# A change to a kernel

A Trainium2 kernel in Tile. Each change is traced through the code before it is run; then its result is given, and at the end why.

## The inputs

From the reference program:

~~~python
D_MODEL = 1024
BATCH = 1
SEQ = 512
DEPTH = 1
GRID_W = 64
CTX_LEN = 256
HEAD_DIM = 128
N_Q_HEADS = 4
N_KV_HEADS = 2
Q_PER_KV = N_Q_HEADS // N_KV_HEADS
ATTN_WIDTH = N_Q_HEADS * HEAD_DIM
KV_WIDTH = N_KV_HEADS * HEAD_DIM
AXIS_DIM = HEAD_DIM // 2
ROPE_THETA = 10000.0
Q_BLOCK = 128
CONV_WIDTH = D_MODEL - ATTN_WIDTH
CONV_K = 3
MIX_WIDTH = ATTN_WIDTH + CONV_WIDTH
Q_END = ATTN_WIDTH
K_END = Q_END + KV_WIDTH
KV_END = K_END + KV_WIDTH
CB_END = KV_END + CONV_WIDTH
CC_END = CB_END + CONV_WIDTH
IN_COLS = CC_END + CONV_WIDTH
N_EXPERTS = 32
TOP_K = 4
D_FF = D_MODEL
SWIGLU_LIMIT = 7.0
SWIGLU_ALPHA = 1.702
MOE_BLOCK = 128
N_MOD = 6
NORM_EPS = 1e-6
kernel_name = "hybrid_conv_gqa_moe_prefix_dit_block"
_first_inputs = setup_inputs
_narrow_inputs = setup_inputs
~~~

The reference program's inputs, by name, type and shape:

~~~text
x: float32 [1, 512, 1024]
c: float32 [1, 1024]
ctx: float32 [1, 256, 1024]
c_ctx: float32 [1024]
w_ada: float32 [1, 1024, 6144]
b_ada: float32 [1, 6144]
g_norm1: float32 [1, 1024]
g_norm2: float32 [1, 1024]
w_in: float32 [1, 1024, 2560]
g_q: float32 [1, 128]
g_k: float32 [1, 128]
w_conv: float32 [1, 3, 512]
w_out: float32 [1, 1024, 1024]
w_router: float32 [1, 1024, 32]
b_router: float32 [1, 32]
w_gate_up: float32 [1, 32, 1024, 2048]
b_gate_up: float32 [1, 32, 2048]
w_down: float32 [1, 32, 1024, 1024]
b_down: float32 [1, 32, 1024]
g_final: float32 [1024]
~~~

## The kernel

This version passes the check below. Parts that the changes do not touch are left out, as marked.

~~~python
from contextlib import ExitStack
import numpy as np
import concourse.bass as bass
import concourse.tile as tile
from concourse import mybir
from concourse._compat import with_exitstack
import concourse._compat as _compat
def _warn_once_fixed(msg, *args, **kwargs):
    kwargs.pop("level", None)
_compat.warn_once_per_call_stack = _warn_once_fixed
_compat.log.warn_once_per_call_stack = _warn_once_fixed
try:
    bass.log.warn_once_per_call_stack = _warn_once_fixed
except Exception:
    pass
F32 = mybir.dt.float32
F32R = mybir.dt.float32r
BF16 = mybir.dt.bfloat16
I32 = mybir.dt.int32
U32 = mybir.dt.uint32
AF = mybir.ActivationFunctionType
OP = mybir.AluOpType
AX = mybir.AxisListType
PSUM = bass.MemoryType.PSUM
DRAM = bass.MemoryType.DRAM
ENG = mybir.EngineType
P = 128
D = 1024
KC = D // P
SEQ = 512
NT = SEQ // P
CTX = 256
NC_T = CTX // P
HD = 128
NQ = 4
NKV = 2
NK = (SEQ + CTX) // P
E = 32
TOPK = 4
NOV = 16
LIN = 8.0
EPS = 1e-6
LIMIT = 7.0
ALPHA = 1.702
SCALE = HD ** -0.5
RING = 3
RING2 = 4
RING3 = 1
ROWS_AT = 13
ON_POOL = (6, 8, 10, 12)
BIAS_AT = (26, 37, 41)
HL = 6
PLAN = ("a0 a1 ctx a2 a3 a4 a5 a6 a7 kv0 xa kv1 xb small q0 r0 r1 q1 r2 r3 cc0 cc1 r4 r5 cx0 r6 r7 r8 cx1 r9 r10 r11 cb0 "
        "r12 r13 r14 cb1 r15 w01 w00 w11 w10")
SPREAD = {9: 3, 10: 5}
SPREAD_END = {6: 0, 7: 1, 8: 2, 9: 4, 10: 6, 11: 7}
SAFE = "the value is built on chip from counts and stays in the range"
def raw_ap(t, offset, dims):
    return bass.AP(tensor=t.tensor, offset=t.offset + offset, ap=dims)
@with_exitstack
def dit_block(ctx, tc, x, c, cx, c_ctx, w_ada, b_ada, g_norm1, g_norm2, w_in, g_q, g_k, w_conv, w_out,
# ... lines 62 to 64 left out
    V, S, G, T, DQ = nc.vector, nc.scalar, nc.gpsimd, nc.tensor, nc.sync
    cst = ctx.enter_context(tc.tile_pool(name="cst", bufs=1))
    ringp = ctx.enter_context(tc.tile_pool(name="ring", bufs=RING))
    hlp = ctx.enter_context(tc.tile_pool(name="hl", bufs=HL))
    xp = ctx.enter_context(tc.tile_pool(name="xp", bufs=1))
    psA = ctx.enter_context(tc.tile_pool(name="psA", bufs=1, space=PSUM))
    psT = ctx.enter_context(tc.tile_pool(name="psT", bufs=1, space=PSUM))
    dram = ctx.enter_context(tc.tile_pool(name="dram", bufs=1, space=DRAM))
    ctx.enter_context(tc.manual_schedule())
    def pair(tag):
        return psA.tile([P, 2, 512], F32, name=tag)
    def bank(tag=None):
        state["bank"] += 1
        return psT.tile([P, 512], F32, name=tag or "TV"[state["bank"] % 2])
    def flat(ap):
        return ap.rearrange("p a b -> p (a b)")
    plan, chunks = [], {}
    state = {"next": 0, "ring": [ringp] * RING, "slot": 0, "bank": 0, "summed": False, "late": 0}
    def add(key, ap, shape):
        plan.append((key, ap, shape))
    def fetch():
        i = state["next"]
        if i >= len(plan):
            return
        key, ap, shape = plan[i]
        if key[0] == "sum" and not state["summed"]:
            state["late"] += 1
            return
        state["next"] += 1
        if callable(ap):
            ap()
            fetch()
            return
        pool = state["ring"][state["slot"] % len(state["ring"])]
        state["slot"] += 1
        t = pool.tile([P, 2048], F32, name="raw")
        if key[0] == "sum":
            ap = ACC[ap * P:(ap + 1) * P, :]
        if key[0] == "rows":
            ap = H2[ap * 2 * P:(ap + 1) * 2 * P, :].rearrange("(t p) d -> p t d", p=P)
        DQ.dma_start(t[:, 0:shape[0]] if len(shape) == 1 else t.rearrange("p (a b) -> p a b", a=shape[0]), ap)
        chunks[key] = t
    def split(key, into=None, eng=V):
        t = chunks.pop(key)
        res = []
        for h in range(2):
            src = t[:, h * 1024:(h + 1) * 1024]
            if into is None:
                hi = hlp.tile([P, 1024], F32R, name="hi")
                lo = hlp.tile([P, 1024], F32R, name="lo")
            else:
                hi, lo = into[:, 2 * h, :], into[:, 2 * h + 1, :]
            S.activation(hi, src, AF.Copy)
            eng.tensor_sub(lo, src, hi)
            res.append((hi, lo))
        fetch()
        return res
    def mm3(o, lh, ll, rh, rl, start, stop):
        T.matmul(o, lh, rh, start=start, stop=False)
        T.matmul(o, lh, rl, start=False, stop=False)
        T.matmul(o, ll, rh, start=False, stop=stop)
    ident = cst.tile([P, P], F32)
    iota = cst.tile([P, P], F32)
    rank = cst.tile([P, NT, E], F32)
    tokp1 = cst.tile([P, NT], F32)
    p513 = cst.tile([P, 1], F32)
    ones_bf = cst.tile([P, P], BF16)
    ones_f = cst.tile([P, P], F32)
    spread = cst.tile([E, 2 * E + 2], F32)
    Ej = cst.tile([P, NT * TOPK, E], F32)
    rk = cst.tile([P, NT * TOPK], F32)
    gates = cst.tile([P, NT * TOPK], F32)
    Mk = cst.tile([P, NT, E], BF16)
    mcol = cst.tile([P, 16], F32)
    front, early = ExitStack(), ExitStack()
    ep = early.enter_context(tc.tile_pool(name="ep", bufs=1, side="right"))
    fp = front.enter_context(tc.tile_pool(name="fp", bufs=1))
    t4 = front.enter_context(tc.tile_pool(name="t4", bufs=3))
    crows = fp.tile([16, P], F32, name="crows", tag="oh")
    DQ.dma_start(crows[0:8, :], c.rearrange("b (k n) -> (b k) n", n=P))
    S.dma_start(crows[8:16, :], c_ctx.rearrange("(k n) -> k n", n=P))
    rows = fp.tile([64, P], F32, name="rows")
    S.dma_start(rows[0:8, :], g_norm1.rearrange("b (k n) -> (b k) n", n=P))
    S.dma_start(rows[8:24, :], raw_ap(b_ada, 0, [[P, 16], [1, P]]))
    S.dma_start(rows[24:36, :], raw_ap(w_conv, 0, [[P, 12], [1, P]]))
    S.dma_start(rows[36:44, :], g_norm2.rearrange("b (k n) -> (b k) n", n=P))
    ada_w, inp, F2 = 6 * D, w_in.shape[2], 2 * D
    xs = {}
    rg = ep.tile([P, 768], F32, name="rg")
    rope_t = rg[:, 0:512].rearrange("p (t c a f) -> p t c a f", t=NT, c=2, a=2)
    gqk = rg[:, 512:768].rearrange("p (a d) -> p a d", a=2)
    wr = fp.tile([P, KC, E], F32)
    br = fp.tile([P, E], F32)
    def load_ctx():
        t = fp.tile([P, NC_T, D], F32, name="ctx_t", tag="s8a")
        xs["ctx"] = t
        for i in range(NC_T):
            DQ.dma_start(t[:, i, :], cx[0, i * P:(i + 1) * P, :])
    def load_x(i0):
        if i0 == 0:
            xs["x"] = fp.tile([P, NT, D], F32, name="x_t", tag="s16x")
        for i in range(i0, i0 + 2):
            DQ.dma_start(xs["x"][:, i, :], x[0, i * P:(i + 1) * P, :])
    def load_small():
        DQ.dma_start(rg[:, 0:512], rope.rearrange("p t c a f -> p (t c a f)"))
        DQ.dma_start(gqk[:, 0, :], raw_ap(g_q, 0, [[0, P], [1, P]]))
        DQ.dma_start(gqk[:, 1, :], raw_ap(g_k, 0, [[0, P], [1, P]]))
        DQ.dma_start(wr, raw_ap(w_router, 0, [[E, P], [P * E, KC], [1, E]]))
        DQ.dma_start(br, raw_ap(b_router, 0, [[0, P], [1, E]]))
    def add_in(name, col, h):
        add((name, h), raw_ap(w_in, h * 4 * P * inp + col, [[inp, P], [P * inp, 4], [1, 512]]), [4, 512])
    def add_rest(*ids):
        for i in ids:
            hf, k = divmod(i, KC)
            add(("rest", i), raw_ap(w_ada, k * P * ada_w + 2048 + hf * 2048, [[ada_w, P], [1, 2048]]), [2048])
    def add_wo(n, h):
        add(("wo", n, h), raw_ap(w_out, h * 4 * P * D + n * 512, [[D, P], [P * D, 4], [1, 512]]), [4, 512])
    cols_of = {"kv": 512, "q": 0, "cc": 1536, "cx": 2048, "cb": 1024}
    for item in PLAN.split():
        if item in ("ctx", "xa", "xb", "small"):
            add(item, {"ctx": load_ctx, "xa": lambda: load_x(0), "xb": lambda: load_x(2), "small": load_small}[item],
                None)
        elif item[0] == "a":
            k = int(item[1:])
            add(("ada", k), raw_ap(w_ada, k * P * ada_w, [[ada_w, P], [1, 2048]]), [2048])
        elif item[0] == "r":
            add_rest(int(item[1:]))
        elif item[0] == "w":
            add_wo(int(item[1]), int(item[2]))
        else:
            add_in(item[:-1], cols_of[item[:-1]], int(item[-1]))
    def add_rows(e, s):
        i = e * 12 + s - ROWS_AT
        if i in (0, 1):
            add(("rows", i), i, [2, D])
    for e in range(E):
        for h in range(2):
            for j in range(4):
                add(("gu", e, h, j),
                    raw_ap(w_gate_up, e * D * F2 + (j // 2) * 4 * P * F2 + (j % 2) * D + h * 512,
                           [[F2, P], [P * F2, 4], [1, 512]]), [4, 512])
                add_rows(e, 4 * h + j)
        for j in range(4):
            add(("dn", e, j), raw_ap(w_down, e * D * D + j * 2 * P * D, [[D, P], [P * D, 2], [1, D]]), [2, D])
            add_rows(e, 8 + j)
    add("gain", raw_ap(g_final, 0, [[0, P], [1, D]]), [D])
    for t in range(NT):
        add(("sum", t), t, [D])
    for _ in range(RING):
        fetch()
    warm = fp.tile([P, 1], F32)
    V.memset(warm, 0.0)
    S.activation(warm, warm, AF.Sigmoid)
    jp = t4.tile([P, P], I32, name="jp", tag="t4")
    G.iota(jp, pattern=[[1, P]], base=0, channel_multiplier=-1)
    V.tensor_scalar(ident, jp, 0.0, None, op0=OP.is_equal)
    tp = bank()
    T.transpose(tp[:, 0:16], crows, ident[0:16, 0:16])
    upper = fp.tile([P, P], BF16)
    V.tensor_scalar(upper, jp, 0.0, None, op0=OP.is_gt)
    V.memset(spread, 1.0)
    V.tensor_scalar(spread[:, 0:E], jp[0:E, 0:E], 0.0, None, op0=OP.is_gt)
    V.tensor_scalar(spread[:, E:2 * E], jp[0:E, 0:E], 0.0, None, op0=OP.is_equal)
    G.iota(iota, pattern=[[1, P]], base=0, channel_multiplier=0, allow_small_or_imprecise_dtypes=True)
    G.iota(tokp1, pattern=[[P, NT]], base=1, channel_multiplier=1, allow_small_or_imprecise_dtypes=True)
    G.iota(p513, pattern=[[0, 1]], base=SEQ + 1, channel_multiplier=1, allow_small_or_imprecise_dtypes=True)
    G.memset(ones_bf, 1.0)
    G.memset(ones_f, 1.0)
    def rnorm(name, ssq, n, width):
        hx = fp.tile([P, n], F32, name=name + "_h")
        y = fp.tile([P, n], F32, name=name + "_r")
        t = fp.tile([P, n], F32, name=name + "_t")
        newton(y, hx, t, ssq, n, width)
        return y
    def newton(*args):
        for _ in newton_steps(*args):
            pass
    def newton_steps(y, hx, t, ssq, n, width):
        V.tensor_scalar(hx, ssq, -0.5 / width, -0.5 * EPS, op0=OP.mult, op1=OP.add)
        yield
        V.tensor_scalar(t.bitcast(I32), hx.bitcast(I32), 1, None, op0=OP.logical_shift_right)
        yield
        V.tensor_scalar(y.bitcast(I32), t.bitcast(I32), -1.0, float(0x5F3759DF + 0x3FC00000), op0=OP.mult, op1=OP.add)
        yield
        for _ in range(3):
            if n == 1:
                V.scalar_tensor_tensor(t, y, hx, y, op0=OP.mult, op1=OP.mult)
            else:
                V.tensor_mul(t, y, y)
                yield
                V.tensor_mul(t, t, hx)
            yield
            V.scalar_tensor_tensor(y, t, 1.5, y, op0=OP.add, op1=OP.mult)
            yield
    ccol = fp.tile([P, 16], F32)
    V.tensor_copy(ccol, tp[:, 0:16])
    sg = fp.tile([P, 16], F32)
    S.activation(sg, ccol, AF.Sigmoid)
    sl = fp.tile([P, 2, KC], F32)
    V.tensor_mul(flat(sl), ccol, sg)
    c4 = fp.tile([P, KC, 4], F32R, name="c4", tag="e0")
    c4f = fp.tile([P, KC, 4], F32, name="c4f", tag="e1")
    slp = sl.rearrange("p a k -> p k a")
    V.tensor_copy(c4[:, :, 0:2], slp)
    V.tensor_sub(c4[:, :, 2:4], slp, c4[:, :, 0:2])
    G.memset(c4f, 0.0)
    G.tensor_copy(c4f[:, :, 0:2], slp)
    ssq = {"c": fp.tile([P, NC_T], F32, name="ssq_c"), "x": fp.tile([P, NT], F32, name="ssq_x")}
    def square(key, src, i):
        j = t4.tile([P, D], F32, name="t4")
        S.activation(j, src[:, i, :], AF.Square, accum_out=ssq[key][:, i:i + 1])
    ad = [pair("S"), pair("J")]
    for k in range(KC):
        raw = chunks.pop(("ada", k))
        def whole(h):
            for n in range(2):
                T.matmul(ad[h][0:4, n, :], c4f[:, k, :], raw[:, h * 1024 + n * 512:h * 1024 + n * 512 + 512],
                         start=k == 0, stop=k == KC - 1)
        if k == 3:
            whole(0)
        else:
            hi = hlp.tile([P, 1024], F32R, name="hi")
            lo = hlp.tile([P, 1024], F32R, name="lo")
            S.activation(hi, raw[:, 0:1024], AF.Copy)
            V.tensor_sub(lo, raw[:, 0:1024], hi)
        whole(1)
        if k != 3:
            for w, last in ((hi, False), (lo, True)):
                for n in range(2):
                    T.matmul(ad[0][0:4, n, :], c4[:, k, :], w[:, n * 512:(n + 1) * 512],
                             start=(k == 0 and not last), stop=(k == KC - 1 and last))
        fetch()
        if k == 3:
# ... lines 298 to 304 left out
            cols = fp.tile([P, 44], F32)
            V.tensor_copy(cols, tp[:, 0:44])
    ctxt = xs["ctx"]
    mod4 = ep.tile([4, 2 * D], F32, name="mod4", tag="s8d")
# ... lines 309 to 314 left out
    m4 = fp.tile([P, 16, 4], F32)
    V.tensor_copy(flat(m4), tp[:, 0:64])
    mod = fp.tile([P, 2, 16], F32)
# ... lines 318 to 321 left out
    hT = [(fp, ep)[i].tile([P, KC, SEQ], F32R, name=f"hT{i}", tag=f"s16h{i}") for i in range(2)]
    hcT = [ep.tile([P, KC, CTX], F32R, name=f"hcT{i}", tag=("s8b", "s8d")[i]) for i in range(2)]
    vrow = ep.tile([P, NK, 256], F32, name="vrow")
    def turn(src, n, cond, dst, k0):
        w = n * P
        per = 512 // w
        p_ = bank()
        h32 = t4.tile([P, 512], F32, name="t4")
# ... lines 330 to 340 left out
    def proj_rows(tag, hs, toks, w, between=None):
        a = pair(tag)
        for k in range(KC):
            hi, lo = w[k // 2]
            sl_ = slice((k % 2) * 512, (k % 2) * 512 + 512)
            for n, t in enumerate(toks):
                ts_ = slice(t * P, (t + 1) * P)
                mm3(a[:, n, :], hs[0][:, k, ts_], hs[1][:, k, ts_], hi[:, sl_], lo[:, sl_], k == 0, k == KC - 1)
            if between:
                between(k)
        return a
    tabs = {}
    def make_tabs(g):
        t_ = fp.tile([P, 2, NT, P], F32, name="tabs", tag=f"mix{1 - g}")
        for cs in range(2):
            for t in range(NT):
                G.tensor_tensor(t_[:, cs, t, :].rearrange("p (h d f) -> p h d f", h=2, d=2),
                                gqk[:, g, :].rearrange("p (h d f) -> p h d f", h=2, d=2),
                                rope_t[:, t, cs, :, None, :].to_broadcast([P, 2, 2, 32]), op=OP.mult)
        tabs[g] = t_
    ssk = fp.tile([P, NK * NKV], F32)
    ssqh = fp.tile([P, NT * NQ], F32)
    def head_ss(dst, a, lo_, nh):
        sq = t4.tile([P, 2, nh, HD], F32, name="t4")
        S.activation(sq.rearrange("p a h d -> p a (h d)"), a[:, :, lo_:lo_ + nh * HD], AF.Square)
        V.tensor_reduce(dst, sq.rearrange("p a h d -> p (a h) d"), axis=AX.X, op=OP.add)
    def rope_pair(dst, a, lo_, nh, g, t0):
        src = a[:, :, lo_:lo_ + nh * HD]
        ca = t4.tile([P, 2, nh * HD], F32, name="t4")
        sb = t4.tile([P, 2, nh * HD], F32, name="t4")
        for dst_, cs in ((ca, 0), (sb, 1)):
            V.tensor_tensor(dst_.rearrange("p a (h d) -> p a h d", h=nh), src.rearrange("p a (h d) -> p a h d", h=nh),
                            tabs[g][:, cs, t0:t0 + 2, None, :].to_broadcast([P, 2, nh, HD]), op=OP.mult)
        cv = ca.rearrange("p a (h d f) -> p (a h) d f", d=2, f=32)
        sv = sb.rearrange("p a (h d f) -> p (a h) d f", d=2, f=32)
        dv = dst.rearrange("p a (h d f) -> p (a h) d f", d=2, f=32)
        V.tensor_sub(dv[:, :, 0, :], cv[:, :, 0, :], sv[:, :, 1, :])
        V.tensor_add(dv[:, :, 1, :], cv[:, :, 1, :], sv[:, :, 0, :])
    def kv_out(a, t0):
        kd = krow[:, t0:t0 + 2, :]
        if t0 < NT:
            rope_pair(kd, a, 0, NKV, 1, t0)
        else:
            V.tensor_tensor(kd.rearrange("p a (h d) -> p a h d", h=NKV),
                            a[:, :, 0:256].rearrange("p a (h d) -> p a h d", h=NKV),
                            gqk[:, 1, None, None, :].to_broadcast([P, 2, NKV, HD]), op=OP.mult)
        S.activation(vrow[:, t0:t0 + 2, :], a[:, :, 256:512], AF.Copy)
        head_ss(ssk[:, t0 * NKV:(t0 + 2) * NKV], a, 0, NKV)
    def k_norm():
        r = rnorm("rk", ssk, NK * NKV, HD)
        k3 = krow.rearrange("p a (h d) -> p (a h) d", h=NKV)
        V.tensor_tensor(k3, k3, r[:, :, None].to_broadcast([P, NK * NKV, HD]), op=OP.mult)
    def q_out(a, t0):
        rope_pair(qrow[:, t0:t0 + 2, :], a, 0, NQ, 0, t0)
        head_ss(ssqh[:, t0 * NQ:(t0 + 2) * NQ], a, 0, NQ)
    def rest(*ids):
        for i in ids:
            hf, k = divmod(i, KC)
            t = chunks.pop(("rest", i))
            v = acc[:, hf * 2048:(hf + 1) * 2048]
            if i < 8:
                V.scalar_tensor_tensor(v, t, sl[:, 0, k:k + 1], v, op0=OP.mult, op1=OP.add)
            else:
                S.activation(t, t, AF.Copy, scale=sl[:, 0, k:k + 1])
                G.tensor_add(v, v, t)
            fetch()
# ... lines 407 to 421 left out
    AHEAD = 2
    def turn_ahead(k):
        if 0 <= k < KC:
            turn(xt, NT, 0, hT, k)
# ... lines 426 to 428 left out
    krow = ep.tile([P, NK, 256], F32, name="krow", tag="s8b")
    kv_out(a, NT)
    a = a2
    acc = fp.tile([P, 4 * D], F32, name="acc", tag="s16x")
    G.memset(acc, 0.0)
    DQ.dma_start(acc[0:1, :], raw_ap(b_ada, 2 * D, [[4 * D, 1], [1, 4 * D]]))
    make_tabs(0)
    rest(0, 1)
# ... lines 437 to 440 left out
    qrow = fp.tile([P, NT, 512], F32, name="qrow", tag="s8a")
# ... lines 442 to 449 left out
    qk = ep.tile([P, NQ * SEQ + NKV * NK * P], F32, name="qk")
    qT = qk[:, 0:4 * SEQ].rearrange("p (h t) -> p h t", h=NQ)
    kT = qk[:, 4 * SEQ:4 * SEQ + 2 * NK * P].rearrange("p (h t) -> p h t", h=NKV)
    ccf = ep.tile([P, 4, SEQ], F32, name="ccf", tag="s8d")
    ccs, cvl, yx = None, None, None
    def turn_k(t0):
        p_ = bank()
        for h in range(NKV):
            for i in range(2):
                T.transpose(p_[:, (2 * h + i) * P:(2 * h + i + 1) * P], krow[:, t0 + i, h * HD:(h + 1) * HD], ident)
        S.activation(kT[:, :, t0 * P:(t0 + 2) * P], p_.rearrange("p (h t) -> p h t", h=NKV), AF.Copy)
    def turn_q(t):
        p_ = bank()
        for h in range(NQ):
            T.transpose(p_[:, h * P:(h + 1) * P], qrow[:, t, h * HD:(h + 1) * HD], ident)
        S.activation(qT[:, :, t * P:(t + 1) * P], p_.rearrange("p (h t) -> p h t", h=NQ), AF.Copy)
    jobs = {}
    def conv_job(w, m):
        if m % 2 == 0:
            jobs["J"] = pair("J")
        o = jobs["J"][:, m % 2, :]
        for k in range(KC):
            hi, lo = w[k // 2]
            sl_ = slice((k % 2) * 512 + m * P, (k % 2) * 512 + (m + 1) * P)
            mm3(o, hi[:, sl_], lo[:, sl_], hT[0][:, k, :], hT[1][:, k, :], k == 0, k == KC - 1)
        return o
    def conv(m):
        u, y = ccf[:, m, :], yx[:, m // 2, m % 2 * 512:m % 2 * 512 + 512]
        cw = [cols[:, 24 + 4 * j + m:25 + 4 * j + m] for j in range(3)]
        S.activation(y, u, AF.Copy, scale=cw[1])
        V.scalar_tensor_tensor(y[:, 1:], u[:, :SEQ - 1], cw[0], y[:, 1:], op0=OP.mult, op1=OP.add)
        V.scalar_tensor_tensor(y[:, :SEQ - 1], u[:, 1:], cw[2], y[:, :SEQ - 1], op0=OP.mult, op1=OP.add)
    def gated(o, m):
        y = yx[:, m // 2, m % 2 * 512:m % 2 * 512 + 512]
        V.tensor_mul(y, o, y)
        S.activation(ccs[:, m, :], y, AF.Copy)
        V.tensor_sub(cvl[:, m, :], y, ccs[:, m, :])
    units = [(h, t) for t in range(NT) for h in range(NQ)]
    prob, stat, PT, mix, pv = {}, {}, {}, {}, {}
    def scores(u):
        h, t = units[u]
        av = flat(pair("S"))
        T.matmul(av[:, 0:512], qT[:, h, t * P:(t + 1) * P], kT[:, h // 2, 0:512], start=True, stop=True)
        T.matmul(av[:, 512:768], qT[:, h, t * P:(t + 1) * P], kT[:, h // 2, 512:768], start=True, stop=True)
        st = t4.tile([P, 4], F32, name="st", tag="st")
        V.tensor_reduce(st[:, 0:1], av[:, 0:768], axis=AX.X, op=OP.max)
        i = t * NQ + h
        V.tensor_scalar(st[:, 2:3], st[:, 0:1], rq[:, i:i + 1], -1.0, op0=OP.mult, op1=OP.mult)
        pr = ep.tile([P, 768], F32, name="pr", tag="rg")
        S.activation(pr, av[:, 0:768], AF.Exp, bias=st[:, 2:3], scale=rq[:, i:i + 1], accum_out=st[:, 3:4])
        prob[u], stat[u] = pr, st
    def norm_p(u):
        st, pr = stat.pop(u), prob[u]
        V.reciprocal(st[:, 3:4], st[:, 3:4])
        S.activation(pr, pr, AF.Copy, scale=st[:, 3:4])
    def turn_p(u):
        pr = prob.pop(u)
        p_ = flat(pair("R"))
        for i in range(NK):
            T.transpose(p_[:, i * P:(i + 1) * P], pr[:, i * P:(i + 1) * P], ident)
        PT[u] = xp.tile([P, NK, P], F32, name="PT", tag=("xh", "xl")[u % 2])
        S.activation(flat(PT[u]), p_[:, 0:768], AF.Copy)
    def values(u):
        h, t = units[u]
        pt = PT.pop(u)
        if h == 0:
            pv[t] = bank("V")
        for i in range(NK):
            T.matmul(pv[t][:, h * P:(h + 1) * P], vrow[:, i, (h // 2) * HD:(h // 2 + 1) * HD], pt[:, i, :],
                     start=i == 0, stop=i == NK - 1)
        if h == NQ - 1:
            p_ = pv.pop(t)
            mix[t] = fp.tile([P, 2, NQ * P], F32R, name="mix", tag=f"mix{t % 2}")
            S.activation(mix[t][:, 0, :], p_, AF.Copy)
            V.tensor_sub(mix[t][:, 1, :], p_, mix[t][:, 0, :])
    def spread_rows(i):
        d = acc[:, i * 512:(i + 1) * 512]
        p_ = bank("T")
        T.matmul(p_, ones_f, d, start=True, stop=True)
        S.activation(d, p_, AF.Copy)
    gt1, sh2, sc2, gt2 = (acc[:, i * D:(i + 1) * D] for i in range(4))
    crow = fp.tile([P, E], F32, name="crow", tag="e1")
    ssw = fp.tile([P, E], F32, name="ssw", tag="e0")
    def router_consts(part):
        p_ = bank("T")
        if part:
            T.matmul(p_[:, 0:E], ones_f, ssw, start=True, stop=True)
            V.tensor_add(crow, p_[:, 0:E], br)
            return
        for i in range(16):
            T.matmul(p_[:, 32 * i:32 * i + 32], acc[:, D + i * P:D + (i + 1) * P], ones_f[:, 0:32], start=True, stop=True)
        V.tensor_copy(mcol, p_[:, 0:512:32])
        V.scalar_tensor_tensor(mcol[:, 8:16], mcol[:, 8:16], 1.0, cols[:, 36:44], op0=OP.add, op1=OP.mult)
        sw = t4.tile([P, KC, E], F32, name="t4")
        V.tensor_tensor(sw, wr, mcol[:, 0:8, None].to_broadcast([P, KC, E]), op=OP.mult)
        V.tensor_reduce(ssw, sw.rearrange("p k e -> p e k"), axis=AX.X, op=OP.add)
        V.tensor_tensor(wr, wr, mcol[:, 8:16, None].to_broadcast([P, KC, E]), op=OP.mult)
    def out_job(t, o, n, part):
        ts_ = slice(t * P, (t + 1) * P)
        for k in (range(4, 8), range(4))[part]:
            hi, lo = wo[n][k // 4][k // 2 % 2]
            sl_ = slice((k % 2) * 512, (k % 2) * 512 + 512)
            if k < NQ:
                lh, ll = mix[t][:, 0, k * P:(k + 1) * P], mix[t][:, 1, k * P:(k + 1) * P]
            else:
                lh, ll = ccs[:, k - NQ, ts_], cvl[:, k - NQ, ts_]
            mm3(o[:, n, :], lh, ll, hi[:, sl_], lo[:, sl_], k == 4, k == 3)
    ss2 = fp.tile([P, NT, 2], F32)
    def residual(n, t, o):
        xv = x1[:, t, n * 512:(n + 1) * 512]
        tm = t4.tile([P, 512], F32, name="t4")
        V.tensor_tensor(tm, o[:, n, :], gt1[:, n * 512:(n + 1) * 512], op=OP.mult)
        V.tensor_add(xv, xv, tm)
    def square2(n, t):
        j = t4.tile([P, 512], F32, name="t4")
        S.activation(j, x1[:, t, n * 512:(n + 1) * 512], AF.Square, accum_out=ss2[:, t, n:n + 1])
    H2 = dram.tile([SEQ + P, D], F32, name="H2")
    ACC = dram.tile([SEQ + P, D], F32, name="ACC")
    pbs, r2s = {}, {}
    m8 = fp.tile([P, NT, 8], F32)
    i8 = fp.tile([P, NT, 8], U32)
    ix = fp.tile([P, NT, TOPK], F32)
    gsum = fp.tile([P, NT], F32)
    ssum = fp.tile([P, NT], F32)
    pick = fp.tile([P, NT, 2], F32)
    onehot = fp.tile([P, NT, P], F32, name="onehot", tag="oh")
    tabA = fp.tile([64, P], F32, name="tabA", tag="rows")
    def turn_x1(t, n, pa=None):
        if pa is None:
            pa = bank("T")
        for k in range(4):
            T.transpose(pa[:, k * P:(k + 1) * P], x1[:, t, (4 * n + k) * P:(4 * n + k + 1) * P], ident)
        S.activation(x1T[:, n * 512:(n + 1) * 512], pa, AF.Copy)
    def logits_of(t, tag, eng=V):
        pb = pbs[t] = bank(tag)
        for k in range(KC):
            T.matmul(pb[0:E, 0:P], wr[:, k, :], x1T[:, k * P:(k + 1) * P], start=k == 0, stop=k == KC - 1)
        if eng is S:
            S.activation(scr[0:E, 0:P], pb[0:E, 0:P], AF.Copy)
        else:
            V.tensor_copy(scr[0:E, 0:P], pb[0:E, 0:P])
    def inv_rms(t):
        V.tensor_add(ssum[:, t:t + 1], ss2[:, t, 0:1], ss2[:, t, 1:2])
        r2s[t] = rnorm(f"n2{t}", ssum[:, t:t + 1], 1, D)
    def rank_a(t):
        pb = pbs[t]
        js = slice(t * TOPK, (t + 1) * TOPK)
        lg = t4.tile([P, E], F32, name="lg", tag="lg", bufs=1)
        T.transpose(pb[:, 128:128 + E], scr[0:E, 0:P], ident[0:E, 0:E])
        V.scalar_tensor_tensor(lg, pb[:, 128:128 + E], r2s[t], crow, op0=OP.mult, op1=OP.add)
        if "lg" in dbg:
            DQ.dma_start(dbg["lg"][t * P:(t + 1) * P, :], lg)
        V.max(m8[:, t, :], lg)
        V.max_index(i8[:, t, :], m8[:, t, :], lg)
        V.tensor_copy(ix[:, t, :], i8[:, t, 0:TOPK])
        V.tensor_tensor(Ej[:, js, :], iota[:, None, 0:E].to_broadcast([P, TOPK, E]),
                        ix[:, t, :, None].to_broadcast([P, TOPK, E]), op=OP.is_equal)
        with nc.allow_low_precision(reason="sums of one-hot rows are 0 or 1"):
            V.tensor_reduce(Mk[:, t, :], Ej[:, js, :].rearrange("p j e -> p e j"), axis=AX.X, op=OP.add)
    def rank_b(t):
        pb = pbs[t]
        js = slice(t * TOPK, (t + 1) * TOPK)
        pc = pb[:, 160:160 + E]
        T.matmul(pc, upper, Mk[:, t, :], start=True, stop=t == 0)
        for t2 in range(t):
            T.matmul(pc, ones_bf, Mk[:, t2, :], start=False, stop=t2 == t - 1)
# ... lines 616 to 621 left out
        S.activation(gates[:, js], gates[:, js], AF.Exp, accum_out=gsum[:, t:t + 1])
    def first_expert(t, gp, halves=(0, 1)):
        for k in range(4 * halves[0], 4 * halves[-1] + 4):
            T.matmul(gp[k // 4][:, (k % 4) * P:(k % 4 + 1) * P], x1[:, t, k * P:(k + 1) * P], onehot[:, t, :],
                     start=t == 0 and k % 4 == 0, stop=t == NT - 1 and k % 4 == 3, skip_group_check=True)
    def slots(t):
        pb = pbs[t]
        js = slice(t * TOPK, (t + 1) * TOPK)
        V.reciprocal(gsum[:, t:t + 1], gsum[:, t:t + 1])
        V.tensor_scalar(gates[:, js], gates[:, js], gsum[:, t:t + 1], None, op0=OP.mult)
        jk = scr[:, P:2 * P].rearrange("p (j e) -> p j e", j=TOPK)
        V.tensor_tensor(jk, Ej[:, js, :], pb[:, None, 160:160 + E].to_broadcast([P, TOPK, E]), op=OP.mult)
        V.tensor_reduce(rk[:, js], jk, axis=AX.X, op=OP.add)
        vt = scr[:, 2 * P:4 * P].rearrange("p (j a e) -> p j a e", j=TOPK, a=2)
        V.tensor_scalar(vt[:, :, 0, :], Ej[:, js, :], tokp1[:, t:t + 1], None, op0=OP.mult)
        V.tensor_tensor(vt[:, :, 1, :], Ej[:, js, :], gates[:, js, None].to_broadcast([P, TOPK, E]), op=OP.mult)
        for j in range(TOPK):
            V.tensor_scalar(scr[:, (4 + j) * P:(5 + j) * P], iota, rk[:, t * TOPK + j:t * TOPK + j + 1], None,
                            op0=OP.is_equal)
    def slots_sum(t):
        pb = pbs[t]
        vt = scr[:, 2 * P:4 * P].rearrange("p (j a e) -> p j a e", j=TOPK, a=2)
        for j in range(TOPK):
            T.matmul(pb[0:2 * E, 256:384], vt[:, j].rearrange("p a e -> p (a e)"), scr[:, (4 + j) * P:(5 + j) * P],
                     start=j == 0, stop=j == TOPK - 1)
        if t == 0:
            V.tensor_copy(tabA, pb[0:2 * E, 256:384])
        else:
            V.tensor_add(tabA, tabA, pb[0:2 * E, 256:384])
    def second_norm(t):
        h2 = t4.tile([P, D], F32, name="t4")
        S.activation(h2, x1[:, t, :], AF.Copy, scale=r2s[t])
        G.tensor_mul(h2, h2, sc2)
        G.tensor_add(h2, h2, sh2)
        G.dma_start(H2[t * P:(t + 1) * P, :], h2)
    steps = [("gu", e, h, j) if h < 2 else ("dn", e, j) for e in range(E) for h in range(3) for j in range(4)]
    parts = {}
    def ahead(i, eng=V):
        if i < len(steps):
            parts[i] = split(steps[i], eng=eng)
    S.activation(warm, warm, AF.Exp)
    o = conv_job(w, 0)
    S.activation(ccf[:, 0, :], o, AF.Copy)
    turn_k(4)
    turn_k(0)
    q_out(a2, 2)
    rq = rnorm("rq", ssqh, NT * NQ, HD)
    V.tensor_scalar(rq, rq, SCALE, None, op0=OP.mult)
    o = conv_job(w, 1)
    S.activation(ccf[:, 1, :], o, AF.Copy)
    turn_k(2)
    for t in range(NT):
        turn_q(t)
    rest(5)
    w2 = split(("cx", 0))
    wo = {0: [None, None], 1: [None, None]}
    zero = t4.tile([P, D], F32, name="t4")
    G.memset(zero, 0.0)
    G.dma_start(H2[SEQ:SEQ + P, :], zero)
    G.dma_start(ACC[SEQ:SEQ + P, :], zero)
    for s in range(16):
        scores(s)
        if s >= 13 and s % 2 == 1:
            rank_a((s - 13) // 2)
        if s >= 12 and s % 2 == 0:
            turn_x1((s - 12) // 2, 0)
        norm_p(s)
        if s == 0:
            rest(6)
        if s == 1:
            w2 += split(("cx", 1))
        if s == 3:
            w = split(("cb", 0))
        if s == 5:
            w += split(("cb", 1))
        if s == 7:
            wo[0][1] = split(("wo", 0, 1))
        if s == 9:
            wo[0][0] = split(("wo", 0, 0))
        if s == 10:
            hx = ep.tile([P, 4, 1024], F32R, name="hx", tag="s16h1")
            wo[1][1] = split(("wo", 1, 1), hx)
            wo[1][0] = split(("wo", 1, 0))
        if s < 2:
            o = conv_job(w, 2 + s)
            S.activation(ccf[:, 2 + s, :], o, AF.Copy)
            rest(*((7, 8), (9,))[s])
        elif s < 6:
            o = conv_job(w2, s - 2)
            V.tensor_mul(ccf[:, s - 2, :], o, ccf[:, s - 2, :])
            rest(*((10, 11), (12,), (13,), (14,))[s - 2])
            if s == 2:
                yx = fp.tile([P, 2, D], F32, name="yx", tag="s8a")
            conv(s - 2)
        elif s < 10:
            m = s - 6
            if m == 0:
                ccs = ep.tile([P, 4, SEQ], F32R, name="ccs", tag="s8d")
                cvl = ep.tile([P, 4, SEQ], F32R, name="cvl", tag="s8b")
            o = conv_job(w, m)
            gated(o, m)
            if s == 6:
                rest(15)
            if s == 8:
                router_consts(0)
            if s == 9:
                x1 = fp.tile([P, NT, D], F32, name="x1", tag="s16h0")
                for t in range(NT):
                    G.dma_start(x1[:, t, :], x[0, t * P:(t + 1) * P, :])
                G.dma_start(yx[:, 1, :], raw_ap(g_norm2, 0, [[0, P], [1, D]]))
        else:
            t, n = divmod(s - 10, 2)
            if n == 0:
                jobs["J"] = pair("J")
            o = jobs["J"]
            out_job(t, o, n, 0)
            if n == 0 and t > 0:
                turn_x1(t - 1, 1)
                inv_rms(t - 1)
            if n == 1 and t > 0:
                rank_b(t - 1)
                slots(t - 1)
            out_job(t, o, n, 1)
            residual(n, t, o)
            if n == 0 and t > 0:
                logits_of(t - 1, "T")
                second_norm(t - 1)
            if n == 1 and t > 0:
                slots_sum(t - 1)
            if n == 1:
                x1T, scr = yx[:, 1, :], yx[:, 0, :]
                DQ.dma_start(ACC[t * P:(t + 1) * P, :], x1[:, t, :])
        if s in SPREAD:
            spread_rows(SPREAD[s])
        if s > 0:
            values(s - 1)
        if s == 8:
            router_consts(1)
        turn_p(s)
        if s in SPREAD_END:
            spread_rows(SPREAD_END[s])
        if s >= 10:
            square2(n, t)
        if s == 11:
            V.scalar_tensor_tensor(sc2, sc2, 1.0, yx[:, 1, :], op0=OP.add, op1=OP.mult)
    t = NT - 1
    o, o2 = pair("S"), pair("R")
    out_job(t, o, 0, 0)
    turn_x1(t - 1, 0)
    values(15)
    out_job(t, o2, 1, 0)
    ahead(0)
    early.close()
    right = ExitStack()
    rp2 = right.enter_context(tc.tile_pool(name="rp2", bufs=RING2, reuse_waits="tile", side="right"))
    m1 = right.enter_context(tc.tile_pool(name="m1", bufs=1, reuse_waits="tile", side="right"))
    state["ring"] = [ringp] + [rp2] * RING2 + [ringp] * (RING - 1)
    state["slot"] = 1
    bias = m1.tile([P, D], F32R, name="bias")
    braw = m1.tile([P, D], F32, name="y", bufs=2)
    gt2r = m1.tile([P, D], F32, name="gt2r")
    fetch()
    for q in range(4):
        DQ.dma_start(braw[q * E:(q + 1) * E, :], b_gate_up[0, :, (q // 2) * D:(q // 2 + 1) * D])
    for _ in range(RING2 - 1):
        fetch()
    turn_x1(t - 1, 1)
    inv_rms(t - 1)
    out_job(t, o, 0, 1)
    logits_of(t - 1, "T")
    residual(0, t, o)
    square2(0, t)
    ahead(1, G)
    out_job(t, o2, 1, 1)
    turn_x1(t, 0, pair("S")[:, 0, :])
    residual(1, t, o2)
    gp = [pair("J")[:, 0, :], pair("R")[:, 0, :]]
    first_expert(0, gp, (0,))
    turn_x1(t, 1, bank("V"))
    square2(1, t)
    DQ.dma_start(ACC[t * P:(t + 1) * P, :], x1[:, t, :])
    rank_a(t - 1)
    first_expert(0, gp, (1,))
    S.activation(gt2r, gt2, AF.Copy)
    inv_rms(t)
    logits_of(t, "V", S)
    ahead(2, G)
    rank_b(t - 1)
    first_expert(1, gp, (0,))
    rank_a(t)
    first_expert(1, gp, (1,))
    first_expert(2, gp)
    rank_b(t)
    slots(t - 1)
    first_expert(t, gp)
    xh0 = xp.tile([P, KC, P], F32R, name="xh")
    xl0 = xp.tile([P, KC, P], F32R, name="xl")
    xf = [t4.tile([P, 4, P], F32, name="t4") for _ in range(2)]
    for k in range(4):
        S.activation(xf[0][:, k, :], gp[0][:, k * P:(k + 1) * P], AF.Identity, scale=mcol[:, 8 + k:9 + k],
                     bias=mcol[:, k:k + 1])
    for k in range(4):
# ... lines 824 to 834 left out
    def products(i, between=None):
        e, s = divmod(i, 12)
        prt = parts.pop(i)
        if s < 8:
            h, j = divmod(s, 4)
# ... lines 840 to 850 left out
            if j == 3:
                T.matmul(a[:, 0, :], selr[:, 0, e:e + 1].to_broadcast([P, P]),
                         bias[:, h * 512:(h + 1) * 512], start=False, stop=True)
            if j >= 3:
                T.matmul(a[:, n, :], selr[:, n, e:e + 1].to_broadcast([P, P]),
                         bias[:, h * 512:(h + 1) * 512], start=False, stop=True)
        else:
            j = s - 8
# ... lines 859 to 882 left out
    def slot_table(pool, name, src, n):
        p_ = bank()
        T.transpose(p_[:, 0:2 * n], src, ident[0:2 * n, 0:2 * n])
        tb = cst.tile([P, 2 * n], F32, name=name + "_t")
        V.tensor_copy(tb, p_[:, 0:2 * n])
        ad_ = pool.tile([P, n], F32, name=name + "_a")
        V.tensor_scalar(ad_, tb[:, 0:n], 0.0, p513, op0=OP.is_equal, op1=OP.mult)
        idx = cst.tile([P, n], I32, name=name + "_i")
        V.scalar_tensor_tensor(idx, tb[:, 0:n], -1.0, ad_, op0=OP.add, op1=OP.add)
        return idx, tb[:, n:2 * n], tb[:, 0:n]
    selr = m1.tile([P, 2, E], F32R, name="selr")
    sgn = m1.tile([P, 1], F32, name="sgn")
    col = m1.tile([P, 2], F32, name="col")
    def biases():
        bhi = m1.tile([P, D], F32R, name="y", bufs=2)
        sel = t4.tile([P, 2, E], F32, name="t4")
# ... lines 899 to 907 left out
        V.scalar_tensor_tensor(bias, bhi, sgn, braw, op0=OP.mult, op1=OP.add)
    def biases_down(part):
        if part == 0:
            state["bd"] = m1.tile([P, D], F32, name="y", bufs=2)
            for q in range(4):
                G.dma_start(state["bd"][q * E:(q + 1) * E, :], b_down[0])
            ge = m2.tile([P, NT * TOPK, E], F32, name="ge", tag="back")
# ... lines 915 to 921 left out
            state["ge"] = ge
        elif part == 1:
            p_ = bank()
            for t in range(NT):
# ... lines 926 to 929 left out
        else:
            bhi = m1.tile([P, D], F32R, name="y", bufs=2)
            S.activation(bhi, state["bd"], AF.Copy)
            V.scalar_tensor_tensor(biasd, bhi, sgn, state["bd"], op0=OP.mult, op1=OP.add)
    def count_blocks(part):
        if part == 0:
# ... lines 936 to 938 left out
            nb = state["nb"] = m1.tile([E, 4], F32, name="nb")
# ... lines 940 to 944 left out
        p_ = bank()
        T.matmul(p_[:, 0:2 * E + 2], state["nb"][:, 0:1].to_broadcast([E, P]), spread, start=True, stop=True)
        V.tensor_copy(pblk, p_[:, 0:2 * E + 2])
        V.tensor_copy(nov, pblk[0:1, 2 * E:2 * E + 2])
    nov = cst.tile([1, 2], I32)
    pblk = cst.tile([P, 2 * E + 2], F32)
# ... lines 951 to 970 left out
    m2 = left.enter_context(tc.tile_pool(name="m2", bufs=1, reuse_waits="tile"))
    biasd = m2.tile([P, D], F32R, name="biasd")
    gall = m2.tile([P, SEQ], F32R, name="gall")
    def gather(e):
        t = m1.tile([P, D], F32, name="xg")
        G.indirect_dma_start(out=t, out_offset=None, in_=H2[:, :],
                             in_offset=bass.IndirectOffsetOnAxis(ap=idx[:, e:e + 1], axis=0))
        xg[e] = t
    def turn_x(e):
        xh = xp.tile([P, KC, P], F32R, name="xh")
        xl = xp.tile([P, KC, P], F32R, name="xl")
        t = xg.pop(e)
        for hf in range(2):
            p_ = bank()
# ... lines 985 to 991 left out
    def spots(e):
        oh = m1.tile([P, NT, 2, P], F32R, name="oh", tag="xg")
        for i in range(2):
            for t in range(NT):
                G.tensor_scalar(oh[:, t, i, :], iota, rank[:, t, e + i:e + i + 1], None, op0=OP.is_equal)
        state["oh"] = oh
        for i, pool in enumerate((xp, m3)):
            xT[e + i] = (pool.tile([P, KC, P], F32R, name="xh"), pool.tile([P, KC, P], F32R, name="xl"))
    def collect(e, k0):
        p_ = bank().rearrange("p (k i n) -> p k i n", k=2, i=2)
        for k in range(2):
            c_ = slice((k0 + k) * P, (k0 + k + 1) * P)
            for t in range(NT):
                for part in range(2):
                    T.matmul(p_[:, k].rearrange("p i n -> p (i n)"), rows2[:, t, part, c_],
                             state["oh"][:, t].rearrange("p i n -> p (i n)"),
                             start=t == 0 and part == 0, stop=t == NT - 1 and part == 1)
        for i in range(2):
            xh, xl = xT[e + i]
            S.activation(xh[:, k0:k0 + 2, :], p_[:, :, i, :], AF.Copy)
            V.tensor_sub(xl[:, k0:k0 + 2, :], p_[:, :, i, :], xh[:, k0:k0 + 2, :])
    KSILU = float(LIMIT * ALPHA / (1.0 + np.exp(-LIMIT * ALPHA)))
    def swiglu(pool, src):
        sg_ = pool.tile([P, 512], F32, name="sg")
        S.activation(sg_, src[:, 0, :], AF.Silu, scale=ALPHA)
        lm = pool.tile([P, 512], F32, name="lm")
        V.tensor_scalar(lm, src[:, 1, :], LIMIT + 1.0, 1.0 - LIMIT, op0=OP.min, op1=OP.max)
        V.scalar_tensor_tensor(sg_, sg_, KSILU, lm, op0=OP.min, op1=OP.mult)
        return sg_
    def turn_a(e, h):
        t = act.pop((e, h))
        p_ = pair("J")[:, 0, :] if e == E - 1 else bank()
        for k in range(4):
            T.transpose(p_[:, k * P:(k + 1) * P], t[:, k * P:(k + 1) * P], ident)
        ah = m2.tile([P, 4, P], F32R, name="ah", bufs=2)
        al = m2.tile([P, 4, P], F32R, name="al", bufs=2)
        S.activation(flat(ah), p_, AF.Copy)
        V.tensor_sub(flat(al), p_, flat(ah))
        aT[e, h] = (ah, al)
    def scatter(y, ix_):
        G.indirect_dma_start(out=ACC[:, :], out_offset=bass.IndirectOffsetOnAxis(ap=ix_, axis=0),
                             in_=y, in_offset=None, compute_op=OP.add)
    G.tensor_scalar(gsl, gsl, 1.0 / ALPHA, None, op0=OP.mult)
    def weigh(y, a, g):
        for n in range(2):
            S.activation(y[:, n * 512:(n + 1) * 512], a[n], AF.Copy, scale=g)
        G.tensor_mul(y, y, gt2r)
    def overflow():
        ov = ExitStack()
        op_ = ov.enter_context(tc.tile_pool(name="op", bufs=1, reuse_waits="tile"))
        nv = nc.values_load(nov[0:1, 0:1], min_val=0, max_val=NOV, skip_runtime_bounds_check_because=SAFE)
        eti = op_.tile([1, NOV], I32, name="eti")
        with tc.If(nv > 0):
            n = NT * TOPK
            blk = op_.tile([P, 4, n], F32, name="blk")
# ... lines 1047 to 1050 left out
            rin = op_.tile([P, n], F32, name="rin")
            V.scalar_tensor_tensor(rin, blk[:, 0, :], -float(P), rk, op0=OP.mult, op1=OP.add)
            pe = op_.tile([P, n, E], F32, name="pe")
# ... lines 1054 to 1059 left out
            for i in range(n):
                vt = op_.tile([P, 2, NOV], F32, name="vt", bufs=2)
# ... lines 1062 to 1065 left out
                R = op_.tile([P, P], F32, name="R", bufs=2)
                V.tensor_scalar(R, iota, rin[:, i:i + 1], None, op0=OP.is_equal)
                T.matmul(p_[0:2 * NOV, 0:P], flat(vt), R, start=i == 0, stop=i == n - 1)
            tbo = op_.tile([2 * NOV, P], F32, name="tbo")
# ... lines 1070 to 1077 left out
            w1 = op_.tile([1, NOV, E], F32, name="w1")
            w2 = op_.tile([1, NOV, E], F32, name="w2")
# ... lines 1080 to 1083 left out
            et = op_.tile([1, NOV], F32, name="et")
            V.tensor_reduce(et, w1, axis=AX.X, op=OP.add)
            V.tensor_copy(eti, et)
            with tc.For_i(0, nv, 1):
                ev = nc.values_load(eti[0:1, 0:1], engines=[ENG.Pool], min_val=0, max_val=E - 1,
                                    skip_runtime_bounds_check_because=SAFE)
                t = op_.tile([P, D], F32, name="xo")
                G.indirect_dma_start(out=t, out_offset=None, in_=H2[:, :],
                                     in_offset=bass.IndirectOffsetOnAxis(ap=ixo[:, 0:1], axis=0))
                xf = op_.tile([P, KC, P], F32, name="xf")
# ... lines 1094 to 1099 left out
                bt = op_.tile([1, 2 * D], F32, name="bt")
                G.dma_start(bt, b_gate_up[0, bass.ds(ev, 1), :])
                V.tensor_scalar(bt[:, D:2 * D], bt[:, D:2 * D], 1.0, None, op0=OP.add)
                af = op_.tile([P, KC, P], F32, name="af")
                for h in range(2):
                    a = pair("J")
                    for j in range(4):
                        m, k0 = j % 2, j // 2 * 4
                        wt = op_.tile([P, 4, 512], F32, name="wt")
# ... lines 1109 to 1113 left out
                    for m in range(2):
                        T.matmul(a[:, m, :], ones_f[0:1, :], bt[:, m * D + h * 512:m * D + h * 512 + 512],
                                 start=False, stop=True)
                    sw = swiglu(op_, a)
                    p_ = bank()
# ... lines 1119 to 1122 left out
                for j in range(4):
                    wt = op_.tile([P, 2, D], F32, name="wt")
# ... lines 1125 to 1130 left out
                y = op_.tile([P, D], F32, name="xo")
                weigh(y, (a[:, 0, :], a[:, 1, :]), gto[:, 0:1])
                scatter(y, ixo[:, 0:1])
                for tab, dt in ((ixo, I32), (gto, F32), (eti, I32)):
                    tm = op_.tile([tab.shape[0], NOV - 1], dt, name="shift", bufs=2)
# ... lines 1136 to 1138 left out
    fin = m2.tile([P, 16], F32, name="fin")
    outs, yy = [], []
    halves = [slice(n * 512, (n + 1) * 512) for n in range(2)]
    def last_rows(n, c_):
        y = m1.tile([P, 512], F32, name="y", bufs=2)
        yh = m2.tile([P, 512], F32R, name="ah", bufs=2)
        yl = m2.tile([P, 512], F32R, name="al", bufs=2)
        V.scalar_tensor_tensor(y, dn[E - 1][n], gsl[:, E - 1:E], gt2r[:, c_], op0=OP.mult, op1=OP.mult)
        S.activation(yh, y, AF.Copy)
        yy.append((y, yh, yl))
    def bias_out(t):
        for n in range(2):
            T.matmul(outs[t][n], gall[:, t * P:(t + 1) * P], biasd[:, n * 512:(n + 1) * 512], start=True, stop=False)
    for i in range(3, len(steps)):
        e, s = divmod(i, 12)
        def prepare():
            if s == 9:
                turn_a(e, 1)
            ahead(i + 2, G if i + 2 in ON_POOL else V)
            if i + 2 - ROWS_AT in (0, 1):
                q = i + 2 - ROWS_AT
                src = chunks.pop(("rows", q))
                for t in range(2):
                    v = src[:, t * D:(t + 1) * D]
                    S.activation(rows2[:, 2 * q + t, 0, :], v, AF.Copy)
                    V.tensor_sub(rows2[:, 2 * q + t, 1, :], v, rows2[:, 2 * q + t, 0, :])
                fetch()
# ... lines 1166 to 1169 left out
        if s == 3 or s == 7:
            act[e, s // 4] = swiglu(m2, gu.pop((e, s // 4)))
        if s == 5:
            turn_a(e, 0)
# ... lines 1174 to 1180 left out
        if s == 4 and e == E - 1:
            back = m2.tile([P, NT, P], F32R, name="back")
# ... lines 1183 to 1189 left out
        if s == 11 and e < E - 1:
            y = m1.tile([P, D], F32, name="y", bufs=2)
            weigh(y, dn.pop(e), gsl[:, e:e + 1])
            scatter(y, idx[:, e:e + 1])
            if e == E - 2:
                state["summed"] = True
                for _ in range(state["late"]):
                    fetch()
# ... lines 1198 to 1202 left out
        if i == 6:
            overflow()
            m3 = left.enter_context(tc.tile_pool(name="m3", bufs=1, reuse_waits="tile"))
            rows2 = m3.tile([P, NT, 2, D], F32R, name="rows2")
            rp3 = left.enter_context(tc.tile_pool(name="rp3", bufs=RING3, reuse_waits="tile"))
# ... lines 1208 to 1212 left out
    junk = m1.tile([P, D], F32, name="junk", tag="xg")
    gain = chunks.pop("gain")[:, 0:D]
    for y, yh, yl in yy:
        V.tensor_sub(yl, y, yh)
    for t in range(NT):
# ... lines 1218 to 1220 left out
        for n, (y, yh, yl) in enumerate(yy):
            if t == 0:
                T.matmul(outs[t][n], back[:, t, :].bitcast(F32), y, start=False, stop=True)
            else:
                T.matmul(outs[t][n], back[:, t, :], yh, start=False, stop=False)
                T.matmul(outs[t][n], back[:, t, :], yl, start=False, stop=True)
    zs = [chunks.pop(("sum", t)) for t in range(NT)]
    def plus(t):
        for n, c_ in enumerate(halves):
            V.tensor_add(zs[t][:, c_], zs[t][:, c_], outs[t][n])
            S.activation(junk[:, c_], zs[t][:, c_], AF.Square, accum_out=fsq[:, n, t:t + 1])
            yield
    fsq = m2.tile([P, 2, NT], F32, name="fsq")
    def scaled(t0, n):
        V.tensor_add(fin[:, t0:t0 + n], fsq[:, 0, t0:t0 + n], fsq[:, 1, t0:t0 + n])
        yield
        yield from newton_steps(fin[:, 4 + t0:4 + t0 + n], fin[:, 8 + t0:8 + t0 + n], fin[:, 12 + t0:12 + t0 + n],
                                fin[:, t0:t0 + n], n, D)
    def finish(t):
        z, r = zs[t], fin[:, 4 + t:5 + t]
        ways = [slice(D, 2 * D)] if t else [slice(D, D + 512), slice(D + 512, 2 * D)]
        for w in ways:
            if t < 3:
                S.activation(z[:, w], z[:, w], AF.Copy, scale=r)
            else:
                V.scalar_tensor_tensor(z[:, w], z[:, 0:D], r, gain, op0=OP.mult, op1=OP.mult)
            DQ.dma_start(out[0, t * P:(t + 1) * P, w.start - D:w.stop - D], z[:, w])
    def in_turn(*gens):
        gens = list(gens)
        while gens:
            for g in list(gens):
                if next(g, gens) is gens:
                    gens.remove(g)
    def later(n, gen):
        for _ in range(n):
            yield
        yield from gen
# ... lines 1258 to 1265 left out
_INS = ["x", "c", "ctx", "c_ctx", "w_ada", "b_ada", "g_norm1", "g_norm2", "w_in", "g_q", "g_k", "w_conv", "w_out",
        "w_router", "b_router", "w_gate_up", "b_gate_up", "w_down", "b_down", "g_final"]
def rope_table():
    grid_w, axis_dim = 64, HD // 2
    t = np.arange(SEQ)
    inv = np.power(np.float32(10000.0), -np.arange(0, axis_dim, 2, dtype=np.float32) / np.float32(axis_dim))
    ang = np.stack([(t // grid_w).astype(np.float32)[:, None] * inv, (t % grid_w).astype(np.float32)[:, None] * inv], 1)
    tab = np.stack([np.cos(ang), np.sin(ang)], 1).astype(np.float32)
    return np.ascontiguousarray(tab.reshape(NT, P, 2, 2, axis_dim // 2).transpose(1, 0, 2, 3, 4))
def kernel(**inputs):
# ... lines 1276 to 1279 left out
    for name in _INS:
        a = np.ascontiguousarray(inputs[name])
        arrays[f"in_{name}_dram"] = a
        args.append(nc.dram_tensor(f"in_{name}_dram", a.shape, mybir.dt.from_np(a.dtype), kind="ExternalInput").ap())
    tab = rope_table()
    arrays["in_rope_dram"] = tab
    args.append(nc.dram_tensor("in_rope_dram", tab.shape, F32, kind="ExternalInput").ap())
    args.append(nc.dram_tensor("out_0_dram", (1, SEQ, D), F32, kind="ExternalOutput").ap())
# ... lines 1288 to 1292 left out
~~~

## The check

Each version is built for the chip and then run in the instruction-level simulator with its race detector on. The run must end, and the outputs must be finite and agree with the reference within bounds. A version can fail by a data race, a semaphore race, a deadlock, NaN or inf, wrong values, a read of memory that it has not written, or a refusal by the build. The simulator fills memory that was never written with NaN and refuses most reads of bytes that still belong to an earlier tile. Tile gives a tile its slot at its first write; tiles of one tag take their slots in the order in which the code first writes them, while other ready work may be reordered; a deadlock over slots is found when the kernel is built.

## Change 1, to the kernel above

~~~diff
--- before.py
+++ after.py
@@ -129,7 +129,8 @@
     tokp1 = cst.tile([P, NT], F32)
     p513 = cst.tile([P, 1], F32)
     ones_bf = cst.tile([P, P], BF16)
-    ones_f = cst.tile([P, P], F32)
+    ones_r = cst.tile([P, P], F32R)
+    ones_f = ones_r.bitcast(F32)
     spread = cst.tile([E, 2 * E + 2], F32)
     Ej = cst.tile([P, NT * TOPK, E], F32)
     rk = cst.tile([P, NT * TOPK], F32)
@@ -229,7 +230,7 @@
     G.iota(tokp1, pattern=[[P, NT]], base=1, channel_multiplier=1, allow_small_or_imprecise_dtypes=True)
     G.iota(p513, pattern=[[0, 1]], base=SEQ + 1, channel_multiplier=1, allow_small_or_imprecise_dtypes=True)
     G.memset(ones_bf, 1.0)
-    G.memset(ones_f, 1.0)
+    V.tensor_scalar(ones_r, jp, 0.0, 1.0, op0=OP.mult, op1=OP.add)
     def rnorm(name, ssq, n, width):
         hx = fp.tile([P, n], F32, name=name + "_h")
         y = fp.tile([P, n], F32, name=name + "_r")
@@ -522,11 +523,18 @@
             mix[t] = fp.tile([P, 2, NQ * P], F32R, name="mix", tag=f"mix{t % 2}")
             S.activation(mix[t][:, 0, :], p_, AF.Copy)
             V.tensor_sub(mix[t][:, 1, :], p_, mix[t][:, 0, :])
+    halved = {}
+    def halve(i):
+        d = acc[:, i * 512:(i + 1) * 512]
+        sp = halved[i] = t4.tile([P, 2, 512], F32R, name="t4")
+        S.activation(sp[:, 0, :], d, AF.Copy)
+        G.tensor_sub(sp[:, 1, :], d, sp[:, 0, :])
     def spread_rows(i):
-        d = acc[:, i * 512:(i + 1) * 512]
+        sp = halved.pop(i)
         p_ = bank("T")
-        T.matmul(p_, ones_f, d, start=True, stop=True)
-        S.activation(d, p_, AF.Copy)
+        for part in range(2):
+            T.matmul(p_, ones_r, sp[:, part, :], start=part == 0, stop=part == 1)
+        S.activation(acc[:, i * 512:(i + 1) * 512], p_, AF.Copy)
     gt1, sh2, sc2, gt2 = (acc[:, i * D:(i + 1) * D] for i in range(4))
     crow = fp.tile([P, E], F32, name="crow", tag="e1")
     ssw = fp.tile([P, E], F32, name="ssw", tag="e0")
@@ -680,6 +688,8 @@
     G.dma_start(H2[SEQ:SEQ + P, :], zero)
     G.dma_start(ACC[SEQ:SEQ + P, :], zero)
     for s in range(16):
+        if s in SPREAD:
+            halve(SPREAD[s])
         scores(s)
         if s >= 13 and s % 2 == 1:
             rank_a((s - 13) // 2)
@@ -759,7 +769,11 @@
             router_consts(1)
         turn_p(s)
         if s in SPREAD_END:
-            spread_rows(SPREAD_END[s])
+            halve(SPREAD_END[s])
+            if s - 1 in SPREAD_END:
+                spread_rows(SPREAD_END[s - 1])
+        elif s - 1 in SPREAD_END:
+            spread_rows(SPREAD_END[s - 1])
         if s >= 10:
             square2(n, t)
         if s == 11:
~~~

### Trace

1. The diff, hunk by hunk.
 - Constants: `ones_r` [128,128] F32R in `cst` replaces the `ones_f` tile; `ones_f` becomes its F32 view.
 - Fill: `G.memset(ones_f, 1.0)` becomes a VectorE `tensor_scalar` from `jp`.
 - `halve(i)`: a new `t4` tile [128,2,512] F32R, high part by ScalarE, low part by GpSimd, kept in `halved[i]`.
 - `spread_rows(i)`: pops that tile and runs two matmuls into a `bank("T")` tile, then copies into `acc`.
 - Loop start: `halve(SPREAD[s])` at s=9 and 10.
 - Loop end: `halve(SPREAD_END[s])` runs at once, but `spread_rows` for it moves one trip later, through `if s - 1` or the `elif`.

2. Constants. `jp` is an I32 iota of finite values, so `jp*0+1` is 1.0 everywhere, and the writer has the F32R dtype. The scalar matmuls that use `ones_f` read the same bytes as F32. The fill is traced before `spread_rows`, `router_consts` and `overflow`, and `jp` is still the live tile that `upper` and `spread` also read. The tile has 512 bytes per partition, as before. This closes.

3. New matmul operands. `ones_r` and `sp[:, part, :]` are both F32R, the output is 512 fp32 columns, one bank, with start on part 0 and stop on part 1. The high part plus residual is the same split as `mix` uses. GpSimd's `tensor_sub` reads `acc` and `sp`, both in SBUF, so the rule that GpSimd cannot touch PSUM is kept.

4. Does the delay hand a consumer unspread data, or let `router_consts(0)` see spread data?
 - Spread trips become: block 0 at s=7, 1 at s=8, 3 and 2 at s=9, 5 and 4 at s=10, 6 at s=11, 7 at s=12.
 - `router_consts(0)` at s=8 reads `acc` columns 1024 to 3071, blocks 2 to 5. All are spread at s=9 or later, and `halve` only reads them.
 - `residual` from s=10 reads `gt1`, blocks 0 and 1, done at s=8.
 - `sc2` is changed at s=11 and holds blocks 4 and 5, done at s=10. `sh2` holds 2 and 3, done at s=9, first read by `second_norm(0)` at s=12.
 - `gt2` holds 6 and 7 and is first read by the `gt2r` copy after the loop.
 The values are in the right state at each reader, and every `halved.pop` has its key.

5. Do the three `t4` slots suffice? `t4` slots are 4 KiB already (`[P, D]` F32), and the new tile is also 4 KiB.
 - s=8: block 1's split and `sw` are live, two.
 - s=9: block 2's split from s=8 and block 3's, two; block 4's comes after `spread_rows(3)`.
 - s=10: block 4's, block 5's and `tm`, three; block 5's is consumed by `spread_rows(5)` before `halve(6)`, and `tm` by its add.
 - s=11 end: block 7's stays. At s=12 `tm`, then `h2`, then `square2`'s `j` come; at most block 7's, `tm` and `h2` overlap, and `tm`'s last reader is traced before `h2`.
 Slots come from a free pool, so a long-lived tile keeps its own slot and the other two serve the rest. There is always a tile whose readers are all traced earlier. No cycle follows from this count.

6. PSUM tag `T`. `psT` is opened with `bufs=1`, and `bank("T")` names the tag `T`, so there is exactly one slot. A new `T` tile can be written only when every access of the previous one is over. The `T` users near each moved `spread_rows` are therefore followed.
 - s=7: `spread_rows(0)` at the end, written and evacuated in the call.
 - s=8: `router_consts(0)`, `router_consts(1)`, then `spread_rows(1)`. Each is self-contained.
 - s=9: `spread_rows(3)`, then `spread_rows(2)`. Self-contained.
 - s=10: `spread_rows(5)`, then `spread_rows(4)`. Self-contained.
 - s=11: t=0, n=1; neither `turn_x1` nor `logits_of` runs. `spread_rows(6)` is alone.

7. s=12 by hand. `divmod(2, 2)` gives t=1, n=0.
 - `turn_x1(0, 0)` writes and empties a `T` tile after `scores(12)`.
 - `if n == 0 and t > 0: turn_x1(t - 1, 1)` does the same again.
 - `logits_of(t - 1, "T")` runs `pb = pbs[t] = bank(tag)` and its matmuls write `pb[0:E, 0:P]`. This `T` tile stays in `pbs[0]`.
 - At the end, 12 is not in `SPREAD_END`, while 11 is, so `elif s - 1 in SPREAD_END: spread_rows(SPREAD_END[s - 1])` calls `spread_rows(7)`. It asks for another `T` tile and its first matmul writes it.

8. Is `pbs[0]` finished by then? Its later accesses are all at s=13, where (t, n) = (1, 1).
 - `rank_a(0)`: `T.transpose(pb[:, 128:128 + E], ...)` and the VectorE read into `lg`.
 - `rank_b(0)`: matmuls into `pb[:, 160:160 + E]`, printed in part.
 - `slots(0)`: reads `pb[:, None, 160:160 + E]`.
 - `slots_sum(0)`: matmuls into `pb[0:2 * E, 256:384]` and the copy to `tabA`.
 So `pbs[0]` is live from the middle of s=12 to the end part of s=13.

9. The cycle. The matmul of `spread_rows(7)` needs the only `T` slot, which waits for the accesses of step 8. Those include TensorE instructions traced after that matmul, and the kernel runs under `tc.manual_schedule()`, so TensorE keeps code order. Tiles of one tag also take slots in code order of first writes. The transpose in `rank_a(0)` stands behind the `spread_rows(7)` matmul, and the matmul waits for the transpose's tile to be released.

10. Does something in the old code close this? There, `spread_rows(7)` ran at the end of s=11, before `logits_of(0, "T")` opened the long-lived tile. The delay by one trip moved it into that tile's life. Tag `V` offers no escape, since `spread_rows` asks for `"T"` by name. No conditional skips the call at s=12.

11. Weighing. The constants, dtypes, block timing and `t4` slots close. The one-slot `T` tag at s=12 does not: `spread_rows(7)` waits for `pbs[0]`, whose last uses come at s=13 behind it on TensorE. This is certain on every schedule, precedes any numerical result, and should appear as a slot deadlock when the kernel is built.

Verdict before the run: it deadlocks (chance of passing: 3 in 100).

### Result

The version deadlocked.

~~~text
DeadlockException: Deadlock detected!
Tile T_1921 (needed by I-1922, InstMatmult from kernel.py::536) is waiting for a slot of tag 'T' (without tag= or offset=, a tile's tag is its name) of pool 'psT' (bufs=1); all of that tag's slots are held by T_1888.
If the tiles on a line above must be live at the same time, raise bufs= for their tag or give some of them another tag.
  line 1302, in kernel: with tile.TileContext(nc) as tc:
~~~

## Trying a fix

Steps 7 to 9 hold the fault: T_1921, first written by I-1922 at kernel.py::536, fits the tile of `spread_rows(7)`, and T_1888 fits `pbs[0]`, which holds the one `T` slot. The delayed spread must stand before `logits_of(0, "T")`, still one trip after its split.

~~~diff
--- before.py
+++ after.py
@@ -692,4 +692,6 @@
             halve(SPREAD[s])
         scores(s)
+        if s - 1 in SPREAD_END:
+            spread_rows(SPREAD_END[s - 1])
         if s >= 13 and s % 2 == 1:
             rank_a((s - 13) // 2)
@@ -771,8 +773,4 @@
         if s in SPREAD_END:
             halve(SPREAD_END[s])
-            if s - 1 in SPREAD_END:
-                spread_rows(SPREAD_END[s - 1])
-        elif s - 1 in SPREAD_END:
-            spread_rows(SPREAD_END[s - 1])
         if s >= 10:
             square2(n, t)
~~~

`spread_rows(7)` now fills and empties its `T` tile before `turn_x1(0, 0)` and `logits_of(0, "T")`. Blocks 0 to 7 keep their trips, so each reader finds the same state, and the `t4` splits live shorter, with at most two held across the moved call. The remaining risk is what the deadlock hid: neither the rest of the build nor the simulator has yet judged the F32R operands, the view `ones_f` or the values. That risk looks small. Chance of passing: 90 in 100.

The patched version passed the check.

The pass confirms that no slot deadlock is left and that the F32R ones, the view and the split hold in the simulator; the patched version was not run on a chip. The patch cures the fault and keeps the one-trip delay. For the six blocks of `SPREAD_END`, it gives up the span from just after `scores(s)` to just after `turn_p(s)` between split and spread. Moving block 7's call alone would have freed the `T` slot as well; that was not run.

## Why change 1 failed

The rule that decides is that on a tag with one slot, a new tile can be written only after the last access of the tile before it. If that access stands later on the same in-order engine, the wait never ends. It comes from `bufs=1` of `psT`, from `tc.manual_schedule()` and from the message. Before the change, `spread_rows(7)` ended within s=11, before `pbs[0]` was first written.

On a chip. The build stops while the instructions are being ordered, so no program exists and nothing reaches a chip.

The trace in hindsight. The decision fell in steps 6 to 9. The counts of step 4 that bear on it hold: blocks 0, 1, 2, 4, 6 and 7 at s=7 to 12, and `router_consts(0)` reading columns 1024 to 3071. Step 8 touches `rank_b`, which is partly left out, but the printed transpose in `rank_a(0)` suffices. The patched version keeps the F32R ones, the split and the 4 KiB `t4` tiles, so the check accepts steps 2 and 3. It also keeps the trips of step 4, and its outputs agree with the reference. The `t4` count of step 5 was made for calls at the trip's end and was not run in that form, since the patched version frees those tiles earlier in the trip.

To carry over. When a call that takes a tile of a one-slot tag is moved to a later loop trip, list the tiles of that tag in the new trip. Check whether one is written before the call and used again after it, either on the same in-order engine or by an instruction that waits, directly or through others, for the call.
